# A change to a kernel

A Trainium2 kernel in raw Bass. Each change is traced through the code before it is run; then its result is given, and at the end why.

## The inputs

From the reference program:

~~~python
D_MODEL = 1024
BATCH = 1
SEQ = 256
DEPTH = 2
GRID_W = 64
CTX_LEN = 256
N_MIXERS = 2
POOL_WINDOWS = (2, 4, 8, 16)
POOL_GROUP = D_MODEL // len(POOL_WINDOWS)
DN_HEADS = 8
DN_DK = D_MODEL // DN_HEADS
DN_DV = D_MODEL // DN_HEADS
DN_CONV = 5
DN_CHUNK = 64
DN_HK = DN_HEADS * DN_DK
DN_HV = DN_HEADS * DN_DV
DN_PROJ = 2 * DN_HK + 2 * DN_HV + 4 * DN_HEADS
N_GROUPS = 4
EXPERTS_PER_GROUP = 4
N_EXPERTS = N_GROUPS * EXPERTS_PER_GROUP
TOP_K = 2
D_EXPERT = D_MODEL // 4
DEEPNORM_ALPHA = (2.0 * DEPTH) ** 0.25
DEEPNORM_BETA = (8.0 * DEPTH) ** -0.25
LN_EPS = 1e-5
N_POOL_LAYERS = (DEPTH + 1) // 2
N_DN_LAYERS = DEPTH // 2
kernel_name = "hybrid_pool_deltanet_moe_prefix_dit"
~~~

The reference program's inputs, by name, type and shape:

~~~text
x: float32 [1, 256, 1024]
c: float32 [1, 1024]
ctx: float32 [1, 256, 1024]
c_ctx: float32 [1024]
w_mod: float32 [2, 1024, 6144]
b_mod: float32 [2, 6144]
ln_g: float32 [2, 2, 1024]
ln_b: float32 [2, 2, 1024]
pool_w: float32 [1, 4, 256, 256]
pool_scale: float32 [1, 1024]
dn_w_in: float32 [1, 1024, 4128]
dn_conv: float32 [1, 5, 3072]
dn_a_log: float32 [1, 2, 8]
dn_dt_bias: float32 [1, 2, 8]
dn_norm: float32 [1, 128]
dn_w_out: float32 [1, 1024, 1024]
w_router: float32 [1024, 16]
b_router: float32 [16]
w_gate: float32 [2, 16, 1024, 256]
w_up: float32 [2, 16, 1024, 256]
w_down: float32 [2, 16, 256, 1024]
~~~

## The kernel

This version passes the check below. Parts that the changes do not touch are left out, as marked.

~~~python
import math
from contextlib import ExitStack
import concourse.bass as bass
from concourse import mybir
F32 = mybir.dt.float32
I32 = mybir.dt.int32
ALU = mybir.AluOpType
ACT = mybir.ActivationFunctionType
AXX = mybir.AxisListType.X
P = 128
D = 1024
KD = D // P
SEQ = 256
CTX = 256
GRID_W = 64
DEPTH = 2
HALF = P // 2
MT = SEQ // HALF
XT = SEQ // P
N_GROUPS = 4
PER_GROUP = 4
N_EXPERTS = N_GROUPS * PER_GROUP
FE = D // 4
FC = FE // P
WINDOWS = (2, 4, 8, 16)
NW = len(WINDOWS)
PG = D // NW
HEADS = 8
TAPS = 5
ALPHA = (2.0 * DEPTH) ** 0.25
LN_EPS = 1e-5
L2_EPS = 1e-6
BANK = 512
NCH = 6 * D // BANK
SHIFT1, SCALE1, GATE1, SHIFT2, SCALE2, GATE2 = range(6)
CONV_ROWS = TAPS * 3 * D // P
C_IDENT, C_ONES, C_UPPER, C_UPPER_IN, C_LOWER_IN, C_IOTA = 0, 1, 2, 3, 4, 5
C_NEG_F, C_NEG_B = 9, 10
C_LEVEL_F, C_LEVEL_B = 11, 18
N_CONST = 25
LEVELS = 7
def declare(nc, ctx):
# ... lines 43 to 45 left out
    def sb(name, shape, dt=F32):
        return ctx.enter_context(nc.sbuf_tensor(name, shape, dt))
# ... lines 48 to 52 left out
    m.bias = sb("mod_bias", [P, 3, BANK])
# ... lines 54 to 60 left out
    m.ps = ctx.enter_context(nc.psum_tensor("banks", [P, 8, BANK], F32))
# ... lines 62 to 68 left out
    v.ones = c[:, C_ONES * P:(C_ONES + 1) * P]
# ... lines 70 to 100 left out
    v.key = s[:, 576:592]
# ... lines 102 to 114 left out
    def __init__(self, n, tiles, x_tiles):
        self.n, self.tiles, self.x_tiles = n, tiles, x_tiles
        self.tag = f"moe{n}_"
        self.h_base = n * MT
def build(nc, in_x, in_c, in_ctx, in_c_ctx, in_w_mod, in_b_mod,
# ... lines 120 to 123 left out
    with ExitStack() as ctx:
# ... lines 125 to 127 left out
        def s(name):
            if name not in sems:
                sems[name] = ctx.enter_context(nc.semaphore(name))
            return sems[name]
        L0 = Layer(0, MT, tuple(range(MT)))
        L1 = Layer(1, XT, (0, 2))
        LN_BASE = {"ln0a_": 0, "ln0b_": MT, "ln1a_": 2 * MT, "ln1b_": 2 * MT + XT}
        H_BASE = {"ln0a_": 0, "ln1a_": MT}
        block = ctx.enter_context(nc.Block())
        def mod_vec(which):
            return m.mod[:, which * D:(which + 1) * D]
# ... lines 139 to 151 left out
        def pe_mod(pe, i, lhs, first):
            for j in range(3):
                pe.wait_ge(s(f"mod_w{j}"), 16 * i + 16)
                if not first:
                    pe.wait_ge(s("mod_copied"), 3 * i + j - 2)
                for k in range(KD):
                    mm = pe.matmul(m.ps[:, j, :], lhs(i, j)[:, k, :], v.mod_ring[j][:, k, :],
                                   start=(k == 0), stop=(k == KD - 1))
                mm.then_inc(s("mod_mm"), 1)
        def act_mod(act, i, layer):
            for j in range(3):
                n = 3 * (i - 4 * layer) + j
                act.wait_ge(s("mod_mm"), 3 * i + j + 1)
                act.copy(m.mod[:, bass.ds(n * BANK, BANK)], m.ps[:, j, :]).then_inc(s("mod_copied"), 1)
        def pool_mod(pool, i, layer):
            for j in range(3):
                n = 3 * (i - 4 * layer) + j
                pool.wait_ge(s("mod_copied"), 3 * i + j + 1)
                pool.wait_ge(s(f"mod_b{j}"), 16 * i + 16)
                dst = m.mod[:, bass.ds(n * BANK, BANK)]
                pool.tensor_tensor(dst, dst, m.bias[:, j, :], ALU.add).then_inc(s("mod_biased"), 1)
        def dve_norm(dve, tag, n, xt, y, y_wait, gate, mod_next, ln_wait):
            b = n % 2
# ... lines 175 to 202 left out
        def dve_modulate(dve, tag, n, xt, ht, which):
            c = LN_BASE[tag] + n
            dve.wait_ge(s("ln_x"), c + 1)
            h = m.h[:, ht, :]
            hc = H_BASE[tag] + n
            dve.scalar_tensor_tensor(out=h, in0=mod_vec(which[1]), scalar=1.0, in1=m.x[:, xt, :],
                                     op0=ALU.add, op1=ALU.mult).then_inc(s("ln_h_scaled"), 1)
            dve.wait_ge(s("ln_h_scaled"), hc + 1)
            dve.tensor_tensor(h, h, mod_vec(which[0]), ALU.add).then_inc(s("ln_h"), 1)
        def act_norm(act, tag, n, xt):
            b = n % 2
            c = LN_BASE[tag] + n
            act.wait_ge(s("ln_var"), c + 1)
            act.activation(v.std[:, b:b + 1], v.mean_var[:, b, 1:2], ACT.Sqrt, bias=v.eps).then_inc(s("ln_std"), 1)
            act.wait_ge(s("ln_centre"), c + 1)
            act.activation(v.tmp[:, b, :], m.x[:, xt, :], ACT.Identity, bias=v.shift_ln[:, b:b + 1],
                           scale=v.rstd[:, b:b + 1]).then_inc(s("ln_normed"), 1)
        v.eps = LN_EPS
        v.l2_eps = L2_EPS
# ... lines 222 to 225 left out
        def expert_dst(half):
            r = m.ring
            return (r[:, 3 * half, :].rearrange("p (k f) -> p k f", k=KD),
                    r[:, 3 * half + 1, :].rearrange("p (k f) -> p k f", k=KD),
                    r[:, 3 * half + 2, :].rearrange("p (k f) -> p k f", k=FC))
        def sp_expert(sp, L, e, half):
            srcs = (w_gate_flat, w_up_flat, w_down_flat)
            for w, dst in zip(srcs, expert_dst(half)):
                rows = D if w is not w_down_flat else FE
                base = (L.n * N_EXPERTS + e) * rows
                src = w[bass.ds(base, rows), :].rearrange("(k p) f -> p k f", p=P)
                sp.dma_start(dst, src).then_inc(s(L.tag + f"w{half}"), 16)
        def group_counts(eng, g):
            nt = eng.value_load(m.meta[0:1, bass.ds(g, 1)], min_val=1, max_val=MT)
            tb = eng.value_load(m.meta[0:1, bass.ds(g + N_GROUPS, 1)], min_val=0, max_val=MT * N_GROUPS)
            return nt, tb
        def sp_moe(sp, L):
            for e in range(2):
                sp_expert(sp, L, e, e)
            sp.wait_ge(s(L.tag + "meta"), 1)
            def group(g, more):
                nt, tb = group_counts(sp, g)
                for e in range(2 + 2 * more):
                    sp.wait_ge(s(L.tag + "down"), 4 * tb + (e + 1) * nt)
                    sp_expert(sp, L, 4 * g + e + 2, e % 2)
            with sp.Fori(0, N_GROUPS - 1) as g:
                group(g, True)
            group(N_GROUPS - 1, False)
        def sp_moe_drained(sp, L):
            nt, tb = group_counts(sp, N_GROUPS - 1)
            sp.wait_ge(s(L.tag + "down"), 4 * tb + 4 * nt)
# ... lines 257 to 284 left out
        def act_router(act, L):
            t_ = L.tag
            for n in range(2 * L.tiles):
                t, half = divmod(n, 2)
                act.wait_ge(s(t_ + "turned"), n + 1)
                act.copy(m.hT[:, 4 * half:4 * half + 4, t * P:(t + 1) * P],
                         m.ps[:, 6 + n % 2, :].rearrange("p (k n) -> p k n", k=4)).then_inc(s(t_ + "hT"), 1)
            act.wait_ge(s(t_ + "logits"), 1)
            act.copy(v.logits_T[:, 0:L.tiles * P], m.ps[0:N_EXPERTS, 4, 0:L.tiles * P]).then_inc(s(t_ + "logits_T"), 1)
            act.wait_ge(s(t_ + "logit_rows"), 1)
            act.activation(v.scores[:, 0:L.tiles * N_EXPERTS], m.ps[:, 5, 0:L.tiles * N_EXPERTS],
                           ACT.Sigmoid).then_inc(s(t_ + "scores"), 1)
        def dve_router(dve, L):
            t_ = L.tag
            T, E, G, Q = L.tiles, N_EXPERTS, N_GROUPS, PER_GROUP
            step = [0]
            def then(ins):
                step[0] += 1
                ins.then_inc(s(t_ + "route_step"), 1)
                dve.wait_ge(s(t_ + "route_step"), step[0])
# ... lines 305 to 369 left out
        def pe_moe(pe, L):
            t_ = L.tag
            T = L.tiles
# ... lines 373 to 431 left out
        def act_moe(act, L):
            t_ = L.tag
            T = L.tiles
# ... lines 435 to 456 left out
        def dve_moe(dve, L):
            t_ = L.tag
            T = L.tiles
# ... lines 460 to 463 left out
            def onehots(g, i, sem):
                for t in range(T):
                    ins = dve.tensor_scalar(v.onehot[:, t, :], v.const_iota[:, bass.ds(i * P, P)],
                                            v.key[:, bass.ds(g + t * N_GROUPS, 1)], None, ALU.is_equal)
                ins.then_inc(s(sem), 1)
# ... lines 469 to 524 left out
        def act_pool(act):
            act.wait_ge(s("pool_gate"), 1)
            for c in range(KD):
                act.wait_ge(s("pooled"), c + 1)
                act.copy(m.hT[:, c, :], m.ps[:, 3 + c % 2, :]).then_inc(s("pooled_T"), 1)
        def pool_y(t):
            return m.ps[:, 3 + 2 * (t % 2):5 + 2 * (t % 2), :].rearrange("p a n -> p (a n)")
        TT = (CTX + SEQ) // P
        CT = CTX // P
        ORDER = ((0, 1, 2, 3), (1, 0, 3, 2))
        a = m.arena
        at = [0]
        def take(n, shape=None, **kw):
            r = a[:, at[0]:at[0] + n]
            at[0] += n
            return r.rearrange(shape, **kw) if shape else r
        pad = [take(2 * 260, "p (s n) -> p s n", s=2), take(2 * 260, "p (s n) -> p s n", s=2),
               take(260, "p (s n) -> p s n", s=1)]
        kT = [take(512) for _ in range(2)]
        qT = [take(256) for _ in range(2)]
        vT = take(512)
        k_rows = take(512, "p (t n) -> p t n", t=TT)
        v_rows = take(512, "p (t n) -> p t n", t=TT)
        q_square = take(256)
        square = take(256, "p (t n) -> p t n", t=XT)
# ... lines 550 to 552 left out
        NBT = [take(512, "p (t n) -> p t n", t=TT) for _ in range(2)]
        QK = [take(256, "p (t n) -> p t n", t=XT) for _ in range(2)]
        X = [take(512, "p (t n) -> p t n", t=TT) for _ in range(2)]
# ... lines 556 to 567 left out
        NV = 2 * HEADS
# ... lines 569 to 571 left out
        assert at[0] <= 14336, at[0]
        conv_rows = k_rows.rearrange("p t n -> p (t n)")[0:CONV_ROWS, 0:P]
        abT = exp_q.rearrange("p d n -> p (d n)")[0:2 * NV, :]
        gcT = Pm[0][0:TT * NV, 0, :]
        along = m.x[:, 1, :].rearrange("p (d t n) -> p d t n", d=2, t=TT)
        k_square, norm = m.x[:, 3, 0:BANK], m.x[:, 3, BANK:2 * BANK]
        gc_dram = nc.dram_tensor("decay_rows", (TT * NV, P), F32).ap()
        oT = m.mod[:, 0:HEADS * SEQ].rearrange("p (h n) -> p h n", h=HEADS)
        head_w = [m.ring[:, 2 * b:2 * b + 2, :].rearrange("p a (c k n) -> p (a c) k n", c=2, k=KD) for b in range(2)]
        w_out = [m.h[:, :, :], m.ring[:, 4:6, :].rearrange("p a (c n) -> p (a c) n", c=2)]
        def vec(x, t, d, h):
            return x[:, bass.ds(t * NV + d * HEADS + h, 1)]
        def vecs(x, d, h):
            return x.rearrange("p (t c) -> p t c", t=TT)[:, :, bass.ds(d * HEADS + h, 1)].to_broadcast([P, TT, P])
        def marks(keys):
            return {k: n + 1 for n, k in enumerate(keys)}
        DIRS = (0, 1)
        LAST = LEVELS - 1
        RP = marks([(k, st, d) for st in range(TT) for k in ("kS", "v", "S") for d in DIRS
                    if not (k == "kS" and st == 0) and not (k == "S" and st == TT - 1)])
        RD = marks([(k, st, d) for st in range(TT) for ks in (("r",), ("vd", "vn"), ("S",)) for d in DIRS for k in ks
                    if not (k == "r" and st == 0) and not (k in ("vd", "S") and st == TT - 1)
                    and not (k == "vn" and st < CT)])
        def bank(n):
            return m.ps[:, n, :]
        def bank4(n):
            return m.ps[:, n, :].rearrange("p (t n) -> p t n", t=TT)
        def P_bank(d):
            return 3 * d
        def sp_heads_first(sp):
            sp.dma_start(conv_rows, in_dn_conv[0].rearrange("j (c n) -> (j c) n", n=P)).then_inc(s("dn_small"), 16)
            sp.dma_start(w_ab, in_dn_w_in[0].rearrange("(k p) n -> p k n", p=P)[:, :, 4 * D:4 * D + 2 * NV]
                         ).then_inc(s("dn_small"), 16)
            sp.dma_start(dt_b, in_dn_dt_bias[0].rearrange("d h -> (d h)").partition_broadcast(P)).then_inc(s("dn_small"), 16)
            sp.dma_start(a_neg, in_dn_a_log[0].rearrange("d h -> (d h)").partition_broadcast(P)).then_inc(s("dn_small"), 16)
            sp.dma_start(norm_g, in_dn_norm[0].partition_broadcast(P)).then_inc(s("dn_small"), 16)
        def sp_head(sp, h, b):
            w = in_dn_w_in[0].rearrange("(k p) n -> p k n", p=P)
            for j, c in enumerate((1, 2, 0, 3)):
                sp.dma_start(head_w[b][:, j, :, :], w[:, :, bass.ds(c * D + h * P, P)]).then_inc(s(f"head_w{b}"), 16)
        SIDE = {"k_rows": (6, 0), "k+": (6, 1), "out-": (6, 2), "q+": (6, 3), "k_norm+": (6, 4), "kk+": (6, 5),
                "v_rows": (7, 0), "v+": (7, 1), "z+": (7, 2), "q_norm+": (7, 3), "qk+": (7, 4)}
        AHEAD = {"k+": 0, "v+": 0, "q+": 1, "z+": 1, "k_norm+": 2, "q_norm+": 2, "kk+": 3, "qk+": 3}
        SETUP = -1
        def side(key, h, use=None):
            b, n = SIDE[key]
            if isinstance(h, int) and h == SETUP:
                return b, AHEAD[key]
            return b, (6 if b == 6 else 5) * h + 4 + (n if use is None else use)
        def side_free(pe, key, h, use=None):
            b, n = side(key, h, use)
            if not (isinstance(n, int) and n == 0):
                pe.wait_ge(s(f"side{b}_read"), n)
        def side_made(mm, key, h):
            mm.then_inc(s(f"side{side(key, h)[0]}_mm"), 1)
        def side_wait(eng, key, h, use=None):
            b, n = side(key, h, use)
            eng.wait_ge(s(f"side{b}_mm"), n + 1)
        def side_done(ins, key, h):
            ins.then_inc(s(f"side{side(key, h)[0]}_read"), 1)
        PROJ = ("k+", "v+", "q+", "z+")
        def pe_project(pe, h, b, j):
            nxt = h + 1
            if j == 0:
                pe.wait_ge(s(f"head_w{b}"), 64 * ((nxt - b) // 2) + 64 if isinstance(h, int) else 32 * (nxt - b) + 64)
            side_free(pe, PROJ[j], h)
            w = head_w[b][:, j, :, :]
            if j < 3:
                n0 = 0 if j < 2 else CTX
                for k in range(KD):
                    mm = pe.matmul(bank(6 + j % 2)[:, 0:CTX + SEQ - n0], w[:, k, :], m.hT[:, k, n0:CTX + SEQ],
                                   start=(k == 0), stop=(k == KD - 1))
            else:
                for t in range(XT):
                    for k in range(KD):
                        mm = pe.matmul(bank(7)[:, t * P:(t + 1) * P], m.hT[:, k, CTX + t * P:CTX + (t + 1) * P],
                                       w[:, k, :], start=(k == 0), stop=(k == KD - 1))
            side_made(mm, PROJ[j], h)
        def act_project(act, h, j):
            side_wait(act, PROJ[j], h)
            ahead = isinstance(h, int) and h == SETUP
            if j < 3:
                if not ahead:
                    act.wait_ge(s("conv_step"), 3 * TAPS * h + TAPS * (j + 1))
                n = 2 if j < 2 else 1
                side_done(act.copy(pad[j][:, :, 2:2 + SEQ], bank(6 + j % 2)[:, 0:n * SEQ].rearrange(
                    "p (s n) -> p s n", s=n)), PROJ[j], h)
            else:
                if not ahead:
                    act.wait_ge(s("z_gate"), h + 1)
                side_done(act.activation(z_silu, bank(7)[:, 0:SEQ].rearrange("p (t n) -> p t n", t=XT), ACT.Silu),
                          PROJ[j], h)
        def conv_out(j, b):
            return (kT[b], vT, qT[b])[j]
        def dve_conv(dve, h, b, j):
            bk, n_side = side(PROJ[j], h)
            dve.wait_ge(s(f"side{bk}_read"), n_side + 1)
            if j == 1 and not (isinstance(h, int) and h == SETUP):
                bk, n_side = side("v_rows", h)
                dve.wait_ge(s(f"side{bk}_read"), n_side + 1)
            n = 2 if j < 2 else 1
            out = conv_out(j, b).rearrange("p (s n) -> p s n", s=n)
            chunk = (HEADS, 2 * HEADS, 0)[j] + 1
            for c in range(TAPS):
                tap = taps[:, bass.ds(h + (c * 3 * HEADS + chunk), 1)]
                src = pad[j][:, :, c:c + SEQ]
                if c == 0:
                    ins = dve.tensor_scalar(out, src, tap, None, ALU.mult)
                else:
                    dve.wait_ge(s("conv_step"), 3 * TAPS * (h + 1) + TAPS * j + c)
                    ins = dve.scalar_tensor_tensor(out=out, in0=src, scalar=tap, in1=out, op0=ALU.mult, op1=ALU.add)
                ins.then_inc(s("conv_step"), 1)
        def act_conv(act, h, b, j):
            act.wait_ge(s("conv_step"), 3 * TAPS * (h + 1) + TAPS * (j + 1))
            act.activation(conv_out(j, b), conv_out(j, b), ACT.Silu).then_inc(s("conv_silu"), 1)
        def pool_square(pool, h, b, j, first=False):
            pool.wait_ge(s("conv_silu"), 3 * (h + 1) + (1, 0, 3)[j])
            if not (isinstance(h, int) and h == SETUP):
                side_wait(pool, ("k_norm+", None, "q_norm+")[j], SETUP if first else h - 1)
            src, dst = ((kT[b], k_square), None, (qT[b], q_square))[j]
            pool.tensor_tensor(dst, src, src, ALU.mult).then_inc(s("squares"), 1)
        def pe_norm(pe, h, j):
            key = ("k_norm+", None, "q_norm+")[j]
            side_free(pe, key, h)
            pe.wait_ge(s("squares"), 2 * (h + 1) + 1 + j // 2)
            src, n = ((k_square, 512), None, (q_square, 256))[j]
            side_made(pe.matmul(bank(6 + j // 2)[:, 0:n], v.ones, src, start=True, stop=True), key, h)
        def act_norm_root(act, h, j):
            key = ("k_norm+", None, "q_norm+")[j]
            side_wait(act, key, h)
            if j == 2:
                act.wait_ge(s("k_normed"), h + 2)
            elif not (isinstance(h, int) and h == SETUP):
                act.wait_ge(s("q_normed"), h + 1)
            n = 512 if j == 0 else 256
            side_done(act.activation(norm[:, 0:n], bank(6 + j // 2)[:, 0:n], ACT.Sqrt, bias=v.l2_eps), key, h)
        def dve_normed(dve, h, b, j):
            key = ("k_norm+", None, "q_norm+")[j]
            bk, n_side = side(key, h)
            dve.wait_ge(s(f"side{bk}_read"), n_side + 1)
            n = 512 if j == 0 else 256
            r = norm[:, 0:n]
            dve.reciprocal(r, r).then_inc(s("norm_step"), 1)
            dve.wait_ge(s("norm_step"), 2 * (h + 1) + 1 + j // 2)
            if j == 0:
                dve.tensor_tensor(kT[b], kT[b], r, ALU.mult).then_inc(s("k_normed"), 1)
            else:
                dve.scalar_tensor_tensor(out=qT[b], in0=r, scalar=float(P) ** -0.5, in1=qT[b], op0=ALU.mult,
                                         op1=ALU.mult).then_inc(s("q_normed"), 1)
        def sp_along(sp, h):
            if not (isinstance(h, int) and h == SETUP):
                sp.wait_ge(s("decay_exp"), 2 * (h + 1))
                sp.wait_ge(s("exp_q"), h + 1)
            rows = gc_dram.rearrange("(t d h) n -> h d t n", t=TT, d=2)[bass.ds(h + 1, 1)]
            for d in DIRS:
                sp.dma_start(along[:, d], rows[0, d].partition_broadcast(P)).then_inc(s("along"), 16)
        def dve_decay(dve, h):
            dve.wait_ge(s("along"), 32 * (h + 1) + 32)
            for d in DIRS:
                neg = m.const[:, (C_NEG_F + d) * P:(C_NEG_F + d + 1) * P].unsqueeze(1).to_broadcast([P, TT, P])
                dve.tensor_tensor(decay[d], along[:, d], neg, ALU.add).then_inc(s("decay_step"), 1)
            for d in DIRS:
                dve.wait_ge(s("decay_step"), 2 * (h + 1) + d + 1)
                dve.tensor_tensor(decay[d], decay[d], vecs(gc, d, h + 1), ALU.subtract).then_inc(s("decay_exp"), 1)
        def act_decay(act, h):
            act.wait_ge(s("along"), 32 * (h + 1) + 32)
            if not (isinstance(h, int) and h == SETUP):
                act.wait_ge(s("q_dec"), 2 * (h + 1))
            act.activation(exp_q.rearrange("p d (t n) -> p d t n", t=XT), along[:, :, CT:TT, :], ACT.Exp
                           ).then_inc(s("exp_q"), 1)
            for d in DIRS:
                act.wait_ge(s("decay_exp"), 2 * (h + 1) + d + 1)
                act.activation(decay[d], decay[d], ACT.Exp).then_inc(s("decay"), 1)
        def pe_products(pe, h, b, j):
            if j == 0:
                side_free(pe, "kk+", h)
                pe.wait_ge(s("k_normed"), h + 2)
                for t in range(TT):
                    mm = pe.matmul(bank(6)[:, t * P:(t + 1) * P], kT[b][:, t * P:(t + 1) * P],
                                   kT[b][:, t * P:(t + 1) * P], start=True, stop=True)
                side_made(mm, "kk+", h)
            else:
                side_free(pe, "qk+", h)
                pe.wait_ge(s("q_normed"), h + 2)
                for t in range(XT):
                    mm = pe.matmul(bank(7)[:, t * P:(t + 1) * P], kT[b][:, (CT + t) * P:(CT + t + 1) * P],
                                   qT[b][:, t * P:(t + 1) * P], start=True, stop=True)
                side_made(mm, "qk+", h)
        def dve_nbt(dve, h, d):
            side_wait(dve, "kk+", h)
            dve.wait_ge(s("decay"), 2 * (h + 1) + d + 1)
            ins = dve.tensor_tensor(NBT[d], decay[d], bank4(6), ALU.mult)
            if d == 0:
                ins.then_inc(s("nbt_step"), 1)
                dve.wait_ge(s("nbt_step"), h + 2)
            else:
                side_done(ins, "kk+", h)
                bk, n_side = side("kk+", h)
                dve.wait_ge(s(f"side{bk}_read"), n_side + 1)
            dve.tensor_tensor(NBT[d], NBT[d], vecs(beta, d, h + 1), ALU.mult).then_inc(s("nbt"), 1)
        def dve_queries(dve, h, b, first):
            side_wait(dve, "qk+", SETUP if first else h - 1)
            if not first:
                dve.wait_ge(s("o_done"), h)
            for d in DIRS:
                ins = dve.tensor_tensor(QK[d], decay[d][:, CT:TT, :],
                                        bank(7)[:, 0:SEQ].rearrange("p (t n) -> p t n", t=XT), ALU.mult)
            side_done(ins, "qk+", h)
            dve.wait_ge(s("exp_q"), h + 1)
            dve.wait_ge(s("q_normed"), h + 1)
            for d in DIRS:
                dve.tensor_tensor(qT_dec[d], qT[b], exp_q[:, d, :], ALU.mult).then_inc(s("q_dec"), 1)
        def pe_rows(pe, h, b, j):
            key = ("k_rows", "v_rows")[j]
            side_free(pe, key, h)
            if j == 1:
                pe.wait_ge(s("conv_silu"), 3 * h + 2)
            for t in range(TT):
                mm = pe.transpose(bank(6 + j)[:, t * P:(t + 1) * P], (kT[b], vT)[j][:, t * P:(t + 1) * P], v.ident)
            side_made(mm, key, h)
        def act_rows(act, h, j):
            key = ("k_rows", "v_rows")[j]
            side_wait(act, key, h)
            side_done(act.copy((k_rows, v_rows)[j], bank4(6 + j)), key, h)
        def pool_gate(pool, h, first):
            bk, n = side("z+", SETUP if first else h - 1)
            pool.wait_ge(s(f"side{bk}_read"), n + 1)
            if not first:
                pool.wait_ge(s("o_gated"), h)
            pool.tensor_tensor(z_gate, z_silu, norm_g.unsqueeze(1).to_broadcast([P, XT, P]), ALU.mult
                               ).then_inc(s("z_gate"), 1)
        def pe_inverse(pe, h, fill):
            def turn(n, d):
                pe.wait_ge(s("inv_x"), 2 * LEVELS * h + 2 * n + d + 1)
                for t in range(TT):
                    mm = pe.transpose(bank(P_bank(d) + 2)[:, t * P:(t + 1) * P], X[d][:, t, :], v.ident)
                mm.then_inc(s("inv_turned"), 1)
            for n in range(LEVELS):
                for d in DIRS:
                    if n == 0:
                        pe.wait_ge(s("nbt"), 2 * h + d + 1)
                    else:
                        pe.wait_ge(s("inv_x"), 2 * LEVELS * h + 2 * n + d - 1)
                    for t in range(TT):
                        out = bank(P_bank(d))[:, t * P:(t + 1) * P]
                        if n == 0:
                            mm = pe.transpose(out, NBT[d][:, t, :], v.ident)
                        else:
                            mm = pe.matmul(out, NBT[d][:, t, :], X[d][:, t, :], start=True, stop=True)
                    mm.then_inc(s("inv_p"), 1)
                    if n >= 1:
                        turn(n - 1, d)
                fill(n)
                if n == 0:
                    continue
                for d in DIRS:
                    pe.wait_ge(s("inv_pm"), 2 * LEVELS * h + 2 * n + d + 1)
                    pe.wait_ge(s("inv_xt"), 2 * LAST * h + 2 * n + d - 1)
                    l, r, out = (XTr[d], Pm[d], P_bank(d) + 1) if n < LAST else (Pm[d], XTr[d], P_bank(d) + 2)
                    for t in range(TT):
                        mm = pe.matmul(bank(out)[:, t * P:(t + 1) * P], l[:, t, :], r[:, t, :], start=True, stop=True)
                    mm.then_inc(s("inv_xp"), 1)
        def act_inverse(act, h, fill):
            for n in range(LAST):
                for d in DIRS:
                    act.wait_ge(s("inv_turned"), 2 * LAST * h + 2 * n + d + 1)
                    act.copy(XTr[d], bank4(P_bank(d) + 2)).then_inc(s("inv_xt"), 1)
                fill(n)
        def dve_inverse(dve, h, fill):
            for n in range(LEVELS):
                for d in DIRS:
                    level = m.const[:, ((C_LEVEL_F, C_LEVEL_B)[d] + n) * P:((C_LEVEL_F, C_LEVEL_B)[d] + n + 1) * P]
                    dve.wait_ge(s("inv_p"), 2 * LEVELS * h + 2 * n + d + 1)
                    dve.tensor_tensor(Pm[d], bank4(P_bank(d)), level.unsqueeze(1).to_broadcast([P, TT, P]), ALU.mult
                                      ).then_inc(s("inv_pm"), 1)
                for d in DIRS:
                    if n == 0:
                        dve.wait_ge(s("inv_pm"), 2 * LEVELS * h + d + 1)
                        ins = dve.tensor_tensor(X[d], v.ident.unsqueeze(1).to_broadcast([P, TT, P]), Pm[d], ALU.subtract)
                    else:
                        dve.wait_ge(s("inv_xp"), 2 * LAST * h + 2 * n + d - 1)
                        dst, b = (X[d], 1) if n < LAST else (XTr[d], 2)
                        ins = dve.tensor_tensor(dst, dst, bank4(P_bank(d) + b), ALU.subtract)
                    ins.then_inc(s("inv_x"), 1)
                fill(n)
        def pe_recur(pe, h, b, fill):
            rd = lambda key: pe.wait_ge(s("rec_done"), len(RD) * h + RD[key])
            pe.wait_ge(s("inv_x"), 2 * LEVELS * (h + 1))
            bk, n = side("v_rows", h)
            pe.wait_ge(s(f"side{bk}_read"), n + 1)
            for st in range(TT):
                for d in DIRS:
                    t = ORDER[d][st]
                    tile = slice(t * P, (t + 1) * P)
                    if st >= 1:
                        rd(("S", st - 1, d))
                        pe.matmul(bank(2 * d)[:, 0:P], kT[b][:, tile], state[d], start=True, stop=True
                                  ).then_inc(s("rec_mm"), 1)
                    if st >= CT:
                        q = slice((t - CT) * P, (t - CT + 1) * P)
                        pe.matmul(bank(4 + t - CT)[:, 0:P], qT_dec[d][:, q], state[d], start=(st == CT), stop=False)
                for d in DIRS:
                    t = ORDER[d][st]
                    if st >= 1:
                        rd(("r", st, d))
                    pe.matmul(bank(2 * d + 1)[:, 0:P], XTr[d][:, t, :], rest[d] if st else v_rows[:, t, :],
                              start=True, stop=True).then_inc(s("rec_mm"), 1)
                for d in DIRS:
                    t = ORDER[d][st]
                    if st < TT - 1:
                        rd(("vd", st, d))
                        pe.matmul(bank(2 * d)[:, 0:P], k_rows[:, t, :], v_dec[d], start=True, stop=True
                                  ).then_inc(s("rec_mm"), 1)
                    if st >= CT:
                        rd(("vn", st, d))
                        mm = pe.matmul(bank(4 + t - CT)[:, 0:P], QK[d][:, t - CT, :], v_new[d], start=False,
                                       stop=(st == TT - 1))
                if st < TT - 1:
                    fill(st)
            mm.then_inc(s("o_done"), 1)
        def dve_recur(dve, h, fill):
            rp = lambda key: dve.wait_ge(s("rec_mm"), len(RP) * h + RP[key])
            own = lambda key: dve.wait_ge(s("rec_done"), len(RD) * h + RD[key])
            done = lambda ins: ins.then_inc(s("rec_done"), 1)
            for st in range(TT):
                for d in DIRS:
                    t = ORDER[d][st]
                    if st >= 1:
                        rp(("kS", st, d))
                        done(dve.scalar_tensor_tensor(out=rest[d], in0=bank(2 * d)[:, 0:P], scalar=vec(neg_eg, t, d, h),
                                                      in1=v_rows[:, t, :], op0=ALU.mult, op1=ALU.add))
                for d in DIRS:
                    t = ORDER[d][st]
                    rp(("v", st, d))
                    if st < TT - 1:
                        done(dve.tensor_scalar(v_dec[d], bank(2 * d + 1)[:, 0:P], vec(bdec, t, d, h), None, ALU.mult))
                    if st >= CT:
                        done(dve.tensor_scalar(v_new[d], bank(2 * d + 1)[:, 0:P], vec(beta, t, d, h), None, ALU.mult))
                for d in DIRS:
                    t = ORDER[d][st]
                    if st < TT - 1:
                        rp(("S", st, d))
                        if st == 0:
                            done(dve.tensor_copy(state[d], bank(2 * d)[:, 0:P]))
                        else:
                            own(("S", st - 1, d))
                            done(dve.scalar_tensor_tensor(out=state[d], in0=state[d], scalar=vec(g_last, t, d, h),
                                                          in1=bank(2 * d)[:, 0:P], op0=ALU.mult, op1=ALU.add))
                fill(st)
        def act_output_rows(act, h):
            act.wait_ge(s("o_done"), h + 1)
            act.copy(o_rows, m.ps[:, 4:6, 0:P]).then_inc(s("o_rows"), 1)
        def act_output_std(act, h):
            act.wait_ge(s("o_squares"), h + 1)
            act.activation(o_ss, o_ss, ACT.Sqrt, bias=v.l2_eps, scale=1.0 / P).then_inc(s("o_std"), 1)
        def dve_output_squares(dve, h):
            dve.wait_ge(s("o_rows"), h + 1)
            dve.tensor_tensor(square, o_rows, o_rows, ALU.mult).then_inc(s("o_step"), 1)
            dve.wait_ge(s("o_step"), 3 * h + 1)
            dve.tensor_reduce(o_ss, square, AXX, ALU.add).then_inc(s("o_squares"), 1)
        def dve_output(dve, h):
            dve.wait_ge(s("o_std"), h + 1)
            dve.reciprocal(o_rs, o_ss).then_inc(s("o_step"), 1)
            dve.wait_ge(s("o_step"), 3 * h + 2)
            dve.tensor_tensor(o_rows, o_rows, o_rs.unsqueeze(2).to_broadcast([P, XT, P]), ALU.mult
                              ).then_inc(s("o_step"), 1)
            dve.wait_ge(s("o_step"), 3 * h + 3)
            dve.wait_ge(s("z_gate"), h + 1)
            dve.tensor_tensor(o_rows, o_rows, z_gate, ALU.mult).then_inc(s("o_gated"), 1)
        def pe_output(pe, h, use=None):
            side_free(pe, "out-", h, use)
            pe.wait_ge(s("o_gated"), h)
            for t in range(XT):
                mm = pe.transpose(bank(6)[:, t * P:(t + 1) * P], o_rows[:, t, :], v.ident)
            side_made(mm, "out-", h)
        def act_output(act, h, use=None):
            side_wait(act, "out-", h, use)
            side_done(act.copy(oT[:, bass.ds(h - 1, 1), :].rearrange("p a n -> p (a n)"), bank(6)[:, 0:SEQ]),
                      "out-", h)
        def pe_head(pe, h, b, first=False, last=False):
            def beside(n):
                if n == 0:
                    pe_rows(pe, h, b, 0)
                if n == 1:
                    pe_rows(pe, h, b, 1)
                if n == 2 and last:
                    pe_output(pe, h, 1)
                if last:
                    return
                if n in (1, 2, 3, 5):
                    pe_project(pe, h, 1 - b, (1, 2, 3, 5).index(n))
                if n == 2:
                    if first:
                        pe.sem_inc(s("side6_mm"), 1)
                    else:
                        pe_output(pe, h)
                if n == 4:
                    pe_norm(pe, h, 0)
                if n == 6:
                    pe_norm(pe, h, 2)
            if not first:
                pe.wait_ge(s("o_rows"), h)
            pe_inverse(pe, h, beside)
            pe_recur(pe, h, b, lambda st: pe_products(pe, h, 1 - b, st) if st < 2 and not last else None)
            if last:
                pe_output(pe, h + 1, 2 - 6)
        def act_head(act, h, b, first=False, last=False):
            act_rows(act, h, 0)
            def beside(n):
                if n == 0:
                    act_rows(act, h, 1)
                    if not first:
                        act_output_std(act, h - 1)
                if n == 1 and last:
                    act_output(act, h, 1)
                if last:
                    return
                if n < 2:
                    act_project(act, h, n)
                if n == 1:
                    if first:
                        act.wait_ge(s("side6_mm"), side("out-", h)[1] + 1)
                        act.sem_inc(s("side6_read"), 1)
                    else:
                        act_output(act, h)
                if n == 2:
                    act_conv(act, h, 1 - b, 0)
                    act_project(act, h, 2)
                if n == 3:
                    act_conv(act, h, 1 - b, 1)
                    act_decay(act, h)
                if n == 4:
                    act_conv(act, h, 1 - b, 2)
                    act_norm_root(act, h, 0)
                if n == 5:
                    act_project(act, h, 3)
                    act_norm_root(act, h, 2)
            act_inverse(act, h, beside)
            act_output_rows(act, h)
            if last:
                act_output_std(act, h)
                act_output(act, h + 1, 2 - 6)
        def dve_head(dve, h, b, first=False, last=False):
            def beside(n):
                if n == 0:
                    dve_queries(dve, h, b, first)
                    if not first:
                        dve_output_squares(dve, h - 1)
                if n == 1 and not first:
                    dve_output(dve, h - 1)
                if last:
                    return
                if n in (2, 3, 4):
                    dve_conv(dve, h, 1 - b, n - 2)
                if n == 2:
                    dve_decay(dve, h)
                if n in (5, 6):
                    dve_normed(dve, h, 1 - b, 2 * (n - 5))
            dve_inverse(dve, h, beside)
            dve_recur(dve, h, lambda st: dve_nbt(dve, h, st - 2) if st >= 2 and not last else None)
            if last:
                dve_output_squares(dve, h)
                dve_output(dve, h)
        def pool_head(pool, h, b, first=False, last=False):
            pool_gate(pool, h, first)
            if not last:
                pool_square(pool, h, 1 - b, 0, first)
                pool_square(pool, h, 1 - b, 2, first)
        def heads(eng, one):
            one(eng, 0, 0, first=True)
            with eng.Fori(0, (HEADS - 2) // 2) as i:
                one(eng, 2 * i + 1, 1)
                one(eng, 2 * i + 2, 0)
            one(eng, HEADS - 1, 1, last=True)
        def pe_dn_setup(pe):
            for n in range(2 * MT):
# ... lines 1048 to 1070 left out
            W = TT * NV
            pe.matmul(bank(3)[:, 0:W], v.upper_in, gate_a, start=True, stop=True)
            pe.matmul(bank(3)[:, W:2 * W], v.lower_in, gate_a, start=True, stop=True)
            pe.matmul(bank(3)[:, 2 * W:3 * W], v.ones, gate_a, start=True, stop=True).then_inc(s("cumulated"), 1)
            pe.wait_ge(s("cum_rows"), 1)
            pe.wait_ge(s("taps"), 1)
            pe.transpose(bank(5)[0:W, 0:P], gc, v.ident).then_inc(s("gc_turned"), 1)
            for j in (0, 2):
                pe_norm(pe, SETUP, j)
            for j in range(2):
                pe_products(pe, SETUP, 0, j)
        def act_dn_setup(act):
            for n in range(2 * MT):
                t, half = divmod(n, 2)
                act.wait_ge(s("dn_turned"), n + 1)
                src = m.ps[:, 6 + n % 2, :].rearrange("p (k n) -> p k n", k=4)
                for seg, c in ((CTX, 0), (0, HALF)):
                    act.copy(m.hT[:, 4 * half:4 * half + 4, seg + t * HALF:seg + (t + 1) * HALF], src[:, :, c:c + HALF]
                             ).then_inc(s("dn_hT"), 1)
            act.wait_ge(s("taps_turned"), 1)
# ... lines 1091 to 1102 left out
            act.wait_ge(s("soft_step"), 2)
            act.activation(soft, soft, ACT.Ln, bias=1.0).then_inc(s("soft_step"), 1)
            act.activation(a_neg, a_neg, ACT.Exp).then_inc(s("soft_step"), 1)
            act.wait_ge(s("gc_turned"), 1)
# ... lines 1107 to 1110 left out
            for j in range(3):
                act_conv(act, SETUP, 0, j)
            for j in (0, 2):
                act_norm_root(act, SETUP, j)
            act_decay(act, SETUP)
        def dve_dn_setup(dve):
# ... lines 1117 to 1119 left out
            def then(ins):
                n[0] += 1
                ins.then_inc(s("dn_step"), 1)
                dve.wait_ge(s("dn_step"), n[0])
# ... lines 1124 to 1134 left out
            W = TT * NV
            three = bank(3)[:, 0:3 * W].rearrange("p (a t c) -> p a t c", a=3, t=TT)
            gc3 = gc.rearrange("p (t c) -> p t c", t=TT)
            for d in DIRS:
                then(dve.tensor_copy(gc3[:, :, d * HEADS:(d + 1) * HEADS], three[:, d, :, d * HEADS:(d + 1) * HEADS]))
            then(dve.tensor_copy(total, bank(3)[:, 2 * W:3 * W]))
            dve.tensor_tensor(bdec, total, gc, ALU.subtract).then_inc(s("cum_rows"), 1)
            dve.wait_ge(s("exps"), 3)
            dve.wait_ge(s("beta"), 1)
            then(dve.tensor_scalar(neg_eg, neg_eg, -1.0, None, ALU.mult))
            then(dve.tensor_tensor(bdec, bdec, beta, ALU.mult))
            dve.wait_ge(s("taps"), 1)
            for j in range(3):
                dve_conv(dve, SETUP, 0, j)
            for j in (0, 2):
                dve_normed(dve, SETUP, 0, j)
            dve_decay(dve, SETUP)
            for d in DIRS:
                dve_nbt(dve, SETUP, d)
        def pe_dn_out(pe):
            pe.wait_ge(s("w_out"), 32)
            pe.wait_ge(s("side6_read"), 6 * (HEADS - 1) + 4 + 3)
            for t in range(XT):
                for half in range(2):
                    for h in range(HEADS):
                        mm = pe.matmul(bank(2 * t + half), oT[:, h, t * P:(t + 1) * P],
                                       w_out[h // 4][:, h % 4, half * BANK:(half + 1) * BANK],
                                       start=(h == 0), stop=(h == HEADS - 1))
                mm.then_inc(s("dn_y"), 1)
        def dn_y(t):
            return m.ps[:, 2 * t:2 * t + 2, :].rearrange("p a n -> p (a n)")
        def ln_loads(act, layer, sub):
            act.dma_start(m.ln[:, 0, :], in_ln_g[layer, sub].partition_broadcast(P)).then_inc(s("ln_vec"), 16)
            act.dma_start(m.ln[:, 1, :], in_ln_b[layer, sub].partition_broadcast(P)).then_inc(s("ln_vec"), 16)
        @block.sync
        def _(sp):
            sp_mod(sp, 0, 0, True)
            with sp.Fori(1, 4) as i:
                sp_mod(sp, i, 0, False)
# ... lines 1174 to 1182 left out
                sp_head(sp, b, b)
            sp.dma_start(w_out[1], in_dn_w_out[0][4 * P:8 * P, :].rearrange("(h p) n -> p h n", p=P)).then_inc(s("w_out"), 16)
            sp.wait_ge(s("in1_h"), MT)
            for t in range(XT):
                sp.dma_start(m.x[HALF:P, 2 * t, :], m.x[0:HALF, 2 * t + 1, :]).then_inc(s("x_moved"), 16)
            sp.wait_ge(s("dn_turned"), 2 * MT)
            sp.dma_start(w_out[0], in_dn_w_out[0][0:4 * P, :].rearrange("(h p) n -> p h n", p=P)).then_inc(s("w_out"), 16)
            sp.wait_ge(s("gcT"), 1)
            sp.dma_start(gc_dram, gcT).then_inc(s("gc_rows"), 16)
            sp.wait_ge(s("gc_rows"), 16)
            sp.wait_ge(s("x_moved"), 32)
            sp_along(sp, SETUP)
            sp_along(sp, 0)
            with sp.Fori(1, HEADS // 2) as i:
                for b in range(2):
                    sp.wait_ge(s("side7_mm"), 10 * i + 5 * b - 8)
                    sp_head(sp, 2 * i + b, b)
                    sp_along(sp, 2 * i + b - 1)
            sp.wait_ge(s("dn_y"), XT)
            sp_moe(sp, L1)
            for n, t in enumerate(L1.x_tiles):
                sp.wait_ge(s("ln_x"), 2 * MT + XT + n + 1)
                sp.dma_start(out_dram[0, n * P:(n + 1) * P, :], m.x[:, t, :]).then_inc(s("stored"), 16)
            sp.wait_ge(s("stored"), 16 * XT)
        @block.gpsimd
        def _(pool):
            pool_mod(pool, 0, 0)
            with pool.Fori(1, 4) as i:
                pool_mod(pool, i, 0)
            for i in range(4, 8):
                pool_mod(pool, i, 1)
            pool.wait_ge(s("cum_rows"), 1)
            pool.wait_ge(s("x_moved"), 32)
            pool_square(pool, SETUP, 0, 0)
            pool_square(pool, SETUP, 0, 2)
            heads(pool, pool_head)
# ... lines 1219 to 1296 left out
            def first_h(tag, biased):
                dve.wait_ge(s("mod_biased"), biased)
                for t in range(MT):
                    h = m.h[:, t, :]
                    dve.scalar_tensor_tensor(out=h, in0=mod_vec(SCALE1), scalar=1.0, in1=m.x[:, t, :],
                                             op0=ALU.add, op1=ALU.mult).then_inc(s(tag + "scaled"), 1)
                    dve.wait_ge(s(tag + "scaled"), t + 1)
                    dve.tensor_tensor(h, h, mod_vec(SHIFT1), ALU.add).then_inc(s(tag + "h"), 1)
# ... lines 1305 to 1342 left out
def constants():
# ... lines 1344 to 1346 left out
    def put(at, value):
        c[:, at * P:at * P + value.shape[1]] = value
# ... lines 1349 to 1353 left out
    put(C_IOTA, np.tile(np.arange(1, MT * P + 1), (P, 1)))
# ... lines 1355 to 1361 left out
    def box(n, k):
        b = np.zeros((n, n))
        for t in range(n):
            lo, hi = max(t - k // 2, 0), min(t + k - k // 2, n)
            b[t, lo:hi] = 1.0 / (hi - lo)
        return b
# ... lines 1368 to 1380 left out
_INS = ["x", "c", "ctx", "c_ctx", "w_mod", "b_mod", "ln_g", "ln_b", "pool_w", "pool_scale", "dn_w_in", "dn_conv",
        "dn_a_log", "dn_dt_bias", "dn_norm", "dn_w_out", "w_router", "b_router", "w_gate", "w_up", "w_down"]
def kernel(**inputs):
# ... lines 1384 to 1390 left out
    for name, a in given:
        a = _np.ascontiguousarray(a)
        arrays[f"in_{name}_dram"] = a
        args.append(nc.dram_tensor(f"in_{name}_dram", a.shape, F32, kind="ExternalInput").ap())
    args.append(nc.dram_tensor("out_dram", (1, SEQ, D), F32, kind="ExternalOutput").ap())
# ... lines 1396 to 1398 left out
~~~

## The check

Each version is built for the chip and then run in the instruction-level simulator with its race detector on. The run must end, and the outputs must be finite and agree with the reference within bounds. A version can fail by a data race, a semaphore race, a deadlock, NaN or inf, wrong values, a read of memory that it has not written, or a refusal by the build. The simulator fills memory that was never written with NaN and refuses most reads of bytes that still belong to an earlier tile.

## Change 1, to the kernel above

~~~diff
--- before.py
+++ after.py
@@ -609,15 +609,18 @@
             w = in_dn_w_in[0].rearrange("(k p) n -> p k n", p=P)
             for j, c in enumerate((1, 2, 0, 3)):
                 sp.dma_start(head_w[b][:, j, :, :], w[:, :, bass.ds(c * D + h * P, P)]).then_inc(s(f"head_w{b}"), 16)
-        SIDE = {"k_rows": (6, 0), "k+": (6, 1), "out-": (6, 2), "q+": (6, 3), "k_norm+": (6, 4), "kk+": (6, 5),
-                "v_rows": (7, 0), "v+": (7, 1), "z+": (7, 2), "q_norm+": (7, 3), "qk+": (7, 4)}
-        AHEAD = {"k+": 0, "v+": 0, "q+": 1, "z+": 1, "k_norm+": 2, "q_norm+": 2, "kk+": 3, "qk+": 3}
+        SIDE = {"k_rows": (6, 0), "k+": (6, 1), "out-": (6, 2), "q+": (6, 3), "k_norm+": (6, 4),
+                "q_norm+": (6, 5), "kk+": (6, 6), "v_rows": (7, 0), "v+": (7, 1), "z+": (7, 2), "qk+": (7, 3)}
+        SIDE6, SIDE7 = 7, 4
+        AHEAD6, AHEAD7 = 5, 3
+        AHEAD = {"k+": 0, "v+": 0, "q+": 1, "z+": 1, "k_norm+": 2, "q_norm+": 3, "kk+": 4, "qk+": 2}
         SETUP = -1
         def side(key, h, use=None):
             b, n = SIDE[key]
             if isinstance(h, int) and h == SETUP:
                 return b, AHEAD[key]
-            return b, (6 if b == 6 else 5) * h + 4 + (n if use is None else use)
+            per, ahead = (SIDE6, AHEAD6) if b == 6 else (SIDE7, AHEAD7)
+            return b, per * h + ahead + (n if use is None else use)
         def side_free(pe, key, h, use=None):
             b, n = side(key, h, use)
             if not (isinstance(n, int) and n == 0):
@@ -695,7 +698,7 @@
             side_free(pe, key, h)
             pe.wait_ge(s("squares"), 2 * (h + 1) + 1 + j // 2)
             src, n = ((k_square, 512), None, (q_square, 256))[j]
-            side_made(pe.matmul(bank(6 + j // 2)[:, 0:n], v.ones, src, start=True, stop=True), key, h)
+            side_made(pe.matmul(bank(6)[:, 0:n], v.ones, src, start=True, stop=True), key, h)
         def act_norm_root(act, h, j):
             key = ("k_norm+", None, "q_norm+")[j]
             side_wait(act, key, h)
@@ -704,7 +707,7 @@
             elif not (isinstance(h, int) and h == SETUP):
                 act.wait_ge(s("q_normed"), h + 1)
             n = 512 if j == 0 else 256
-            side_done(act.activation(norm[:, 0:n], bank(6 + j // 2)[:, 0:n], ACT.Sqrt, bias=v.l2_eps), key, h)
+            side_done(act.activation(norm[:, 0:n], bank(6)[:, 0:n], ACT.Sqrt, bias=v.l2_eps), key, h)
         def dve_normed(dve, h, b, j):
             key = ("k_norm+", None, "q_norm+")[j]
             bk, n_side = side(key, h)
@@ -960,6 +963,8 @@
                     return
                 if n in (1, 2, 3, 5):
                     pe_project(pe, h, 1 - b, (1, 2, 3, 5).index(n))
+                if n == 5:
+                    pe_norm(pe, h, 2)
                 if n == 2:
                     if first:
                         pe.sem_inc(s("side6_mm"), 1)
@@ -967,14 +972,12 @@
                         pe_output(pe, h)
                 if n == 4:
                     pe_norm(pe, h, 0)
-                if n == 6:
-                    pe_norm(pe, h, 2)
             if not first:
                 pe.wait_ge(s("o_rows"), h)
             pe_inverse(pe, h, beside)
             pe_recur(pe, h, b, lambda st: pe_products(pe, h, 1 - b, st) if st < 2 and not last else None)
             if last:
-                pe_output(pe, h + 1, 2 - 6)
+                pe_output(pe, h + 1, 2 - SIDE6)
         def act_head(act, h, b, first=False, last=False):
             act_rows(act, h, 0)
             def beside(n):
@@ -989,44 +992,44 @@
                 if n < 2:
                     act_project(act, h, n)
                 if n == 1:
+                    act_conv(act, h, 1 - b, 0)
                     if first:
                         act.wait_ge(s("side6_mm"), side("out-", h)[1] + 1)
                         act.sem_inc(s("side6_read"), 1)
                     else:
                         act_output(act, h)
                 if n == 2:
-                    act_conv(act, h, 1 - b, 0)
                     act_project(act, h, 2)
-                if n == 3:
                     act_conv(act, h, 1 - b, 1)
                     act_decay(act, h)
-                if n == 4:
+                if n == 3:
                     act_conv(act, h, 1 - b, 2)
                     act_norm_root(act, h, 0)
+                if n == 4:
+                    act_norm_root(act, h, 2)
                 if n == 5:
                     act_project(act, h, 3)
-                    act_norm_root(act, h, 2)
             act_inverse(act, h, beside)
             act_output_rows(act, h)
             if last:
                 act_output_std(act, h)
-                act_output(act, h + 1, 2 - 6)
+                act_output(act, h + 1, 2 - SIDE6)
         def dve_head(dve, h, b, first=False, last=False):
             def beside(n):
                 if n == 0:
                     dve_queries(dve, h, b, first)
                     if not first:
                         dve_output_squares(dve, h - 1)
+                if n in (1, 2, 3) and not last:
+                    dve_conv(dve, h, 1 - b, n - 1)
                 if n == 1 and not first:
                     dve_output(dve, h - 1)
                 if last:
                     return
-                if n in (2, 3, 4):
-                    dve_conv(dve, h, 1 - b, n - 2)
-                if n == 2:
+                if n == 1:
                     dve_decay(dve, h)
-                if n in (5, 6):
-                    dve_normed(dve, h, 1 - b, 2 * (n - 5))
+                if n in (4, 5):
+                    dve_normed(dve, h, 1 - b, 2 * (n - 4))
             dve_inverse(dve, h, beside)
             dve_recur(dve, h, lambda st: dve_nbt(dve, h, st - 2) if st >= 2 and not last else None)
             if last:
@@ -1153,7 +1156,7 @@
                 dve_nbt(dve, SETUP, d)
         def pe_dn_out(pe):
             pe.wait_ge(s("w_out"), 32)
-            pe.wait_ge(s("side6_read"), 6 * (HEADS - 1) + 4 + 3)
+            pe.wait_ge(s("side6_read"), SIDE6 * (HEADS - 1) + AHEAD6 + 3)
             for t in range(XT):
                 for half in range(2):
                     for h in range(HEADS):
@@ -1195,7 +1198,7 @@
             sp_along(sp, 0)
             with sp.Fori(1, HEADS // 2) as i:
                 for b in range(2):
-                    sp.wait_ge(s("side7_mm"), 10 * i + 5 * b - 8)
+                    sp.wait_ge(s("side7_mm"), SIDE7 * (2 * i + b - 3) + AHEAD7 + 3)
                     sp_head(sp, 2 * i + b, b)
                     sp_along(sp, 2 * i + b - 1)
             sp.wait_ge(s("dn_y"), XT)
~~~

### Trace

1. The diff, in order.
 - `SIDE`, `SIDE6, SIDE7`, `AHEAD6, AHEAD7`, `AHEAD`, `side`: "q_norm+" moves from bank 7 to bank 6. Per head bank 6 has 7 uses and bank 7 has 4; setup has 5 and 3. Semaphores `side6_mm/read`, `side7_mm/read`.
 - `pe_norm`, `act_norm_root`: bank 6 for both j.
 - `pe_head`: `pe_norm(pe, h, 2)` goes from fill 6 to fill 5; last output use is `2 - SIDE6`.
 - `act_head`: conv 0, 1, 2 go to fills 1, 2, 3; decay to 2; norm roots to 3 and 4; z+ stays in 5.
 - `dve_head`: conv at 1, 2, 3; decay at 1; normed at 4 and 5.
 - `pe_dn_out`: the constant is rebuilt.
 - SP loop: the `side7_mm` threshold is rebuilt.

2. Does PE issue order match the indices? Per head on bank 6: k_rows (fill 0), k+ (1), out- (2), q+ (3), k_norm+ (4), q_norm+ (5), kk+ (recur st 0), which is 0..6. On bank 7: v_rows (1), v+ (2), z+ (5), qk+ (st 1), which is 0..3. Setup on bank 6 shows k_norm 2, q_norm 3, kk 4 in the printed tail; `AHEAD` puts k+ 0 and q+ 1. Bank 7 has v+ 0, z+ 1, qk+ 2. The projection calls of setup lie in left-out lines of pe_dn_setup; the printed indices need only k+ before q+ and v+ before z+. Head 0's k_rows then gets n = 7*0+5 = 5, the setup total; v_rows gets 3. The counts agree.

3. Do the readers follow the same order? ACT on bank 6: k_rows, k+ (fill 0), out- (1), q+ (2), k_norm (3), q_norm (4); DVE reads kk+ and increments only at d = 1. ACT on bank 7: v_rows (0), v+ (1), z+ (5); DVE reads qk+ in the next head's fill 0. Could ACT and DVE increments of one read semaphore swap? Each PE use waits `pe.wait_ge(s(f"side{b}_read"), n)` for all earlier reads, and a reader waits for its matmul, so the chain is strict. This same chain keeps PE writes off bank 6 while it is read, which the Trainium skill's PSUM page makes a hardware error otherwise.

4. The dummy out- of head 0. `pe.sem_inc(s("side6_mm"), 1)` is a sequencer instruction; the PSUM page warns that such an increment does not wait for a matmul in flight. Could it count for k+ (ACT waits for 7)? k+ is issued in fill 1, before the n = 1 `inv_xp` matmuls; the top of n = 2 waits on `inv_x`, which DVE posts after those, and the TensorE page says matmuls complete in program order. So k+ has posted 7 first and the dummy makes 8. On ACT, `act.sem_inc(s("side6_read"), 1)` now follows `act_conv(act, h, 1 - b, 0)`, which waits for DVE conv 0, which waits on the k+ read. That ordering is tight.

5. Does moving `act_norm_root(act, h, 2)` to ACT fill 4 stall on PE fill 5 in a cycle? PE at n = 5 needs `inv_x` from DVE n = 4 and, in fill 5, the v+ read (ACT fill 1), the k_norm read (ACT fill 3) and `squares` 2(h+1)+2 (Pool after conv 2, ACT fill 3). DVE n = 4 needs `inv_xp` n = 4, whose `inv_xt` is ACT's n = 3 copy, issued before ACT fill 3. After fill 5 PE needs `inv_xt` 2*5+d-1 = 9+d: ACT's n = 4 copies, before ACT fill 4. ACT also waits `k_normed` h+2, from DVE fill 4, which waits on the k_norm read and on its own `norm_step`. No edge returns.

6. ACT fill 3: `act_norm_root(0)` waits on PE fill 4. That needs the q+ read (ACT fill 2) and `squares` 2(h+1)+1 (conv 0, ACT fill 1). Conv 2 needs DVE fill 3, hence xp n = 3 after PE fill 3; q+ there needs the out- read, ACT fill 1. It proceeds.

7. ACT fills 1 and 2. v+ waits on PE fill 2, which needs v_rows read (ACT fill 0). Conv 0 needs DVE fill 1: xp n = 1, issued after PE fill 1, and the k+ read in ACT fill 0. out- needs `o_gated` h, which DVE posts in fill 1 after conv 0; `o_std` comes from ACT fill 0. Conv 1 needs DVE fill 2, whose xp n = 2 follows PE fill 2 and ACT's n = 1 copies. The v+ read there is in ACT fill 1. Every edge points backwards.

8. DVE fill 1 now holds `dve_decay`. Data: `along` 32(h+1)+32. For h = 1 SP passes `side7_mm` 4*(2+0-3)+3+3 = 2, then waits `decay_exp` 4 and `exp_q` 2, both posted in head 0. Is `decay[d]` still being read? Its last readers are `dve_nbt` in the preceding recurrence and `dve_queries` in fill 0, both on DVE, whose queue is FIFO; before the decay write DVE passes fill 1's `conv_step` waits, far behind. ACT's `act_decay` in fill 2 waits `q_dec` 2(h+1), posted in fill 0, before overwriting `exp_q`, and `decay_exp` before its Exp.

9. Earlier conv writes. `kT[1-b]` was last read by PE in head h-1's kS matmuls; DVE waited `rec_mm` for those. `qT[1-b]` was last read by DVE's q_dec in head h-1 and by an older qk+ already consumed. `vT` waits on the v_rows read of this head. `pad[j]` rewriting keeps its `conv_step` waits, and conv_step and conv_silu still count j in order 0, 1, 2.

10. `norm` and squares. Pool's `q_square` write waits `side6_mm` for q_norm of h-1: 7(h-1)+5+5+1 = 7h+4, a PE-only count; with `first`, 4. The `norm` buffer: j = 2 waits `k_normed` h+2, j = 0 waits `q_normed` h+1. DVE fill 5 waits the q_norm read from ACT fill 4. kk+ then waits for `side6_read` 7h+11, that is q_norm read; qk+ waits 4h+6, z+ read in ACT fill 5, and `q_normed`. In setup q_norm waits for 3 (k_norm read) and kk+ for 4.

11. SP threshold. The weights of head h' go into the buffer last used by z+ of iteration h'-3, whose count is 4(h'-3)+3+2+1. h' = 2 gives 2 (setup z+ index 1, plus 1), h' = 3 gives 6, h' = 7 gives 22. All match. q+ precedes z+ on PE, so its move between counts costs nothing. The inner expression is -1 at i = 1, b = 0; the product is 2. The Trainium skill does not say how such an expression is lowered, and no printed line makes it fail.

12. Last head, h = 7. k_rows is 54. `pe_output(h, 1)` is 55 and waits 55 reads; `pe_output(h+1, 2-7)` is 56+5-5 = 56. `pe_dn_out` waits 49+5+3 = 57 reads. DVE's `n in (1, 2, 3) and not last` skips conv and still runs `dve_output(h-1)`. Exact.

13. Weighing. No count, bank or wait disagrees, and the wait graph has no cycle. The riskiest new access is q_norm+ written into bank 6 right after k_norm+; `side_free` at 7h+10 closes it, with `k_normed` protecting `norm`. The remaining doubt is in the left-out setup lines and the negative intermediate value. Forecast: the version passes.

Verdict before the run: it passes the check (chance of passing: 88 in 100).

### Result

The version passed the check.

## Why change 1 passed

A near version failed with a semaphore race:

~~~text
SemaphoreRace: Activation (I-1218) increments semaphore 174:side6_read from 7 to 8 and is not ordered after DVE (I-6016)'s wait for it >= 7, which can be met by Activation (I-1209) (incremented it to 7) and also by this update: on hardware the wait may pass after either.
~~~

From that version to this one:

~~~diff
--- before.py
+++ after.py
@@ -993,4 +993,5 @@
                     act_project(act, h, n)
                 if n == 1:
+                    act_conv(act, h, 1 - b, 0)
                     if first:
                         act.wait_ge(s("side6_mm"), side("out-", h)[1] + 1)
@@ -998,5 +999,4 @@
                     else:
                         act_output(act, h)
-                    act_conv(act, h, 1 - b, 0)
                 if n == 2:
                     act_project(act, h, 2)
@@ -1021,10 +1021,10 @@
                     if not first:
                         dve_output_squares(dve, h - 1)
+                if n in (1, 2, 3) and not last:
+                    dve_conv(dve, h, 1 - b, n - 1)
                 if n == 1 and not first:
                     dve_output(dve, h - 1)
                 if last:
                     return
-                if n in (1, 2, 3):
-                    dve_conv(dve, h, 1 - b, n - 1)
                 if n == 1:
                     dve_decay(dve, h)
~~~

The weak place is head 0's dummy use of "out-". The k+ read raises `side6_read` from 6 to 7, and `dve_conv` with j = 0 waits for 7. ACT then runs `act.sem_inc(s("side6_read"), 1)`, which raises it to 8.

The original kernel ran conv 0 in fill 2. There DVE had already waited for the n = 2 `inv_xp`. That needs ACT's n = 1 `inv_xt` copies, which follow the k+ read in ACT's queue. Change 1 runs conv 0 in fill 1, where the n = 1 `inv_xp` needs only ACT's n = 0 copies, issued before that read.

The order is now made by `act_conv(act, h, 1 - b, 0)` placed before the dummy. It waits on `conv_step`, which DVE raises only after its wait on the k+ read has passed.

The near version placed that call after the dummy. Its message reports this loss: the 7 to 8 increment "is not ordered after DVE (I-6016)'s wait for it >= 7". The dummy's own wait, `side6_mm` at 8, does not help, because PE reaches its `sem_inc` through `inv_x` increments that DVE posts before fill 1.

The deciding rule behind the message: unless the waiting engine is already ordered after the wait's intended increment, another increment that could meet the wait must be ordered after that wait or after the increments that the wait counts. The DVE reordering does not matter in head 0, where `dve_output` is skipped.

On a chip. No chip run of this version is shown, and a pass in the simulator leaves that open.

The trace in hindsight. The forecast was right. Step 4 decided it: it followed the dummy back through `act_conv` and DVE conv 0 to the wait on the k+ read. It did not note that moving conv 0 to fill 1 had removed the original ordering.

Step 3 is false in "Each PE use waits": head 0's "out-" is a bare `pe.sem_inc` with no `side_free`, so the chain skips that use.

Step 13 names q_norm+ in bank 6 as the riskiest access; the near run points to the dummy increment.

Step 11 is false in "its move between counts": "q+" stays at (6, 3) in `SIDE`, and the use that moves is "q_norm+", which reads no head weights. Its "the product is 2" is false as well: at i = 1, b = 0 the product is -4, and the whole threshold is 2.

The recounted thresholds hold, among them 2, 6 and 22 for SP and 57 in `pe_dn_out`. The pass settles, for the simulator, the doubts over the left-out setup lines and the -1 intermediate.

To carry over. When a semaphore wait moves to an earlier stage, check that it is still ordered after its intended increment, or that each later increment able to meet it is ordered after the wait or after the increments that the wait counts, bare `sem_inc` placeholders included.
